# A change to a kernel

A Trainium2 kernel in raw Bass. Each change is traced through the code before it is run; then its result is given, and at the end why.

## The inputs

From the reference program:

~~~python
D_MODEL = 1024
BATCH = 1
SEQ = 512
DEPTH = 2
DEC_BATCH = 1
DEC_SEQ = 32
PAST_LEN = 128
CHUNK = 64
Q_BLOCK = 128
HEAD_DIM = 64
ROPE_THETA = 10000.0
NORM_EPS = 1e-6
A_HEADS = 6
IDX_HEADS = 4
IDX_DIM = 64
TOPK_MAX = 256
B_HEADS = 6
FORGET_BIAS_INIT = 3.0
POOL_WINDOWS = (2, 4, 8, 16)
POOL_GROUPS = 4
POOL_GROUP_DIM = 64
POOL_WIDTH = POOL_GROUPS * POOL_GROUP_DIM
POOL_HIST = max(POOL_WINDOWS) - 1
D_FF = 2816
N_EXPERTS = 8
TOP_K_EXPERTS = 2
D_FF_EXPERT = 1408
N_DENSE = (DEPTH + 1) // 2
N_MOE = DEPTH // 2
IN_SIZES = (A_HEADS * HEAD_DIM, HEAD_DIM, HEAD_DIM, IDX_HEADS * IDX_DIM, IDX_HEADS, IDX_DIM,
            B_HEADS * HEAD_DIM, B_HEADS * HEAD_DIM, B_HEADS * HEAD_DIM, B_HEADS, POOL_WIDTH, 3 * D_MODEL)
IN_SPLITS = tuple(int(v) for v in np.cumsum(IN_SIZES)[:-1])
N_IN = int(sum(IN_SIZES))
kernel_name = 'hybrid_streaming_encoder_step'
~~~

The reference program's inputs, by name, type and shape:

~~~text
x_prompt: float32 [1, 512, 1024]
x_sample: float32 [1, 32, 1024]
cache_a_kvi: float32 [2, 1, 128, 3, 64]
cache_b_kv: float32 [2, 1, 128, 2, 6, 64]
cache_b_logf: float32 [2, 1, 128, 6]
state_c_pool: float32 [2, 1, 15, 256]
c_prompt: float32 [1, 1024]
c_sample: float32 [1, 1024]
ada_w: float32 [2, 1024, 6144]
ada_b: float32 [2, 6144]
norm_mix_g: float32 [2, 1024]
w_in: float32 [2, 1024, 5322]
b_forget: float32 [2, 6]
pool_w: float32 [2, 4, 64, 64]
pool_scale: float32 [2, 256]
w_br_a: float32 [2, 384, 1024]
w_br_b: float32 [2, 384, 1024]
w_br_c: float32 [2, 256, 1024]
w_out: float32 [2, 1024, 1024]
norm_ffn_g: float32 [2, 1024]
ffn_w_gate: float32 [1, 1024, 2816]
ffn_w_up: float32 [1, 1024, 2816]
ffn_w_down: float32 [1, 2816, 1024]
moe_router_w: float32 [1, 1024, 8]
moe_router_b: float32 [1, 8]
moe_w_gate: float32 [1, 8, 1024, 1408]
moe_w_up: float32 [1, 8, 1024, 1408]
moe_w_down: float32 [1, 8, 1408, 1024]
final_norm_g: float32 [1024]
~~~

## The kernel

This version passes the check below. Parts that the changes do not touch are left out, as marked.

~~~python
import numpy as np
import concourse.bass as bass
from concourse import mybir
from concourse.alu_op_type import AluOpType as ALU
from contextlib import ExitStack
FP = mybir.dt.float32
BF = mybir.dt.bfloat16
FR = mybir.dt.float32r
ACT = mybir.ActivationFunctionType
AX = mybir.AxisListType
ds = bass.ds
P = 128
D = 1024
KD = D // P
SEQ, DEC, PAST = 512, 32, 128
# ... lines 16 to 19 left out
SAMPLE = TILES - 1
HD = 64
AH = BH = 6
# ... lines 23 to 27 left out
FEXP = 1408
FLO = 6
FB = FEXP // P
HALVES = 2
# ... lines 32 to 39 left out
AQ, AK, AV, IQ = 0, 384, 448, 512
IW, IK = 768, 772
BQ, BK, BV = 836, 1220, 1604
BF_, CU, GL = 1988, 1994, 2250
# ... lines 44 to 50 left out
NSLOT = 4
SLOT = 2048
# ... lines 53 to 55 left out
ROWS = [P, P, P, P, DEC]
MOFF = [0, 128, 384, 768, 1280]
MTOT = 1440
KEYS = SEQ + PAST + DEC
KCOL = [0, 0, 0, 0, SEQ]
# ... lines 61 to 64 left out
class Ring:
    def __init__(self):
        self.n = {"begun": 0, "split": 0}
        self.fills, self.last, self.plan = [0] * NSLOT, [None] * NSLOT, {}
    def phase(self, name, iters, dmas, kind="begun", slots=NSLOT):
        n, per, after, own, before = len(dmas), [0] * NSLOT, [], [], []
# ... lines 71 to 85 left out
    def slot(self, name, j):
# ... lines 87 to 91 left out
    def full(self, name, it, j):
        _, _, fills, per, after, _, _, _, slots = self.plan[name]
        return (it * per[j % slots] + (fills[j % slots] + after[j])) * 16
    def value(self, kind, index):
        return index + 2 if kind == "begun" else index * 2 + 2
    def free(self, name, it, j, late=0):
        kind, first, _, _, _, n, own, before, slots = self.plan[name]
        if j >= slots:
            return [(kind, self.value(kind, it * n + (first + j - slots + late)))]
# ... lines 101 to 106 left out
class Chain:
    def __init__(self, eng, sem):
        self.eng, self.sem, self.base, self.k = eng, sem, 0, 0
    def link(self, ins):
        self.k += 1
        ins.then_inc(self.sem, 1)
        self.eng.wait_ge(self.sem, self.base + self.k)
    def enter(self, it, start, per):
        self.total = self.base + self.k
        self.base, self.k, self.per = (it - start) * per + self.total, 0, per
    def after_loop(self, iters, per):
        self.base, self.k = iters * per + self.total, 0
    def leave(self, iters):
        assert self.k == self.per, (self.k, self.per)
        self.base, self.k = self.total + iters * self.per, 0
def encoder_step(nc, t_in, t_out):
    ring = Ring()
    for L in range(DEPTH):
        ring.phase(("ada", L), 6, [1] * 4)
        ring.phase(("z", L), ZITER, [1] * ZBODY)
        ring.phase(("gates", L), GITER, [1] * GBODY, slots=2)
# ... lines 128 to 132 left out
    with ctx:
# ... lines 134 to 137 left out
        place = {"next": start}
        def sb(name, shape, dt=FP, over=None):
            n = int(np.prod(shape[1:])) * (2 if dt == BF else 4)
            n += -n % 32
            if over is None:
                at = place["next"]
                place["next"] += n
                assert place["next"] <= start + size, name
            else:
                at, room = place[over]
                assert n <= room, name
            place[name] = (at, n)
            return nc.alloc_sbuf_tensor_at(name, shape, dt, offset=at)
# ... lines 151 to 156 left out
        slots = sb("slots", [P, NSLOT, SLOT])
        oT = sb("oT", [P, KD, NTOK])
        qk = sb("qk", [P, 1760])
        pp = sb("pp", [P, 2, 2, 512])
        amask = sb("amask", [P, MTOT], BF)
        cmask = sb("cmask", [P, P], BF)
        ident = sb("ident", [P, P])
        identb = sb("identb", [P, P], BF)
        ones = sb("ones", [P, P])
        tri = sb("tri", [P, P])
        cs = sb("cs", [P, TILES, 2, 32])
        past = sb("past", [P, 966])
        vecT = sb("vecT", [P, DEPTH, V_ROWS])
        csil = sb("csil", [P, KD, 2])
        mod = sb("mod", [P, 48, 2])
        scl = sb("scl", [P, 2, KD, 2])
# ... lines 173 to 178 stand in the diff
        iota = sb("iota", [P, CAP + 2], over="amask")
        etab = sb("etab", [P, MAX_PASS + 1], mybir.dt.int32, over="cmask")
        m8 = sb("m8", [P, 8])
        stat = sb("stat", [P, 4])
        nmax = sb("nmax", [P, 12])
        rsum = sb("rsum", [P, 2, AH])
        rinv = sb("rinv", [P, 2, AH])
        hR = sb("hR", [P, 2, KD, NTOK], FR, over="z")
        hidR = sb("hidR", [P, 2, FB, NTOK], FR, over="gT")
        wR = sb("wR", [P, 2, 2, KD * P], FR, over="hT")
        hL = sb("hL", [P, KD, NTOK], FR, over="hT")
        gates_at = place["gT"][0]
        place["gT_last"] = (gates_at + 2 * KD * NTOK * 4, KD * NTOK * 4)
        hH = sb("hH", [P, KD, NTOK], FR, over="gT_last")
# ... lines 193 to 198 stand in the diff
            place["_piece"] = (g_at["next"], g_at["end"] - g_at["next"])
            t = sb(name, shape, dt, over="_piece")
            g_at["next"] = place[name][0] + place[name][1]
            return t
        hg = over_gates("hg", [P, KD, 2, CAP], FR)
        hidE = over_gates("hidE", [P, FB, 2, CAP], FR)
        w_extra = over_gates("w_extra", [P, 2, KD * P], FR)
        pick = over_gates("pick", [P, TILES, CAP], FR)
        pickT = over_gates("pickT", [CH, 2, NTOK], FR)
        yR = over_gates("yR", [CH, 2, 2, 2, P], FR)
        yT = over_gates("yT", [P, 2, CAP], FP)
        w_pp = sb("w_pp", [P, 2, KD * P], FR, over="pp")
        wE = [wR[:, 0], wR[:, 1], w_extra[:, :, :], w_pp[:, :, :]]
# ... lines 212 to 222 left out
        ikT = qk[:, 2 * NTOK:2 * NTOK + KEYS]
# ... lines 224 to 229 left out
        bkT = hTf[:, 3 * NTOK:3 * NTOK + 3 * KEYS].rearrange("p (b n) -> p b n", b=3)
        akT = hTf[:, 3 * NTOK + 3 * KEYS:3 * NTOK + 4 * KEYS]
        probs = [pp[:, 0, i, :] for i in range(2)]
        probsT = [pp[:, 1, i, :] for i in range(2)]
# ... lines 234 to 257 left out
        ps = ctx.enter_context(nc.psum_tensor("ps", [P, 8, 512], FP))
# ... lines 259 to 268 left out
        pw_high, pw_split = sem("pw_high"), sem("pw_split")
# ... lines 270 to 302 left out
        cum_ready, cum_evac = sem("cum_ready"), sem("cum_evac")
        pm_ready, pm_evac, po_ready, po_evac = sem("pm_ready"), sem("pm_evac"), sem("po_ready"), sem("po_evac")
        at_ready, at_evac_act, at_evac_dve = sem("at_ready"), sem("at_evac_act"), sem("at_evac_dve")
        s_ready, mx_ready, p_ready = sem("s_ready"), sem("mx_ready"), sem("p_ready")
        pt_ready, pt_evac, pv_done = sem("pt_ready"), sem("pt_evac"), sem("pv_done")
        o_evac, ot_ready, ot_evac = sem("o_evac"), sem("ot_ready"), sem("ot_evac")
# ... lines 309 to 316 left out
        act_chain, dve_chain = sem("act_chain"), sem("dve_chain")
        NZ = ZITER * ZBODY * TILES
        NATT = TILES * 2 * AH
        NTM = TILES * 2
        def xu(L, stage):
            base = sum(KD * (1 + HALVES) for l in range(L))
            return base + {"start": 0, "out": KD, "ffn": KD * (1 + HALVES)}[stage]
        fexp_base = [0, HALVES]
        items = [(t, m, h) for t in (SAMPLE, 0, 1, 2, 3) for m in range(2) for h in range(AH)]
        def key_blocks(t):
            if t == SAMPLE:
                return [(0, PAST, "past"), (PAST, DEC, SAMPLE)]
            return [(s * P, P, s) for s in range(t + 1)]
# ... lines 330 to 351 left out
        def _(sp):
            sp.dma_start(xin[:, 0:SAMPLE, :], t_in["x_prompt"][0].rearrange("(t p) d -> p t d", p=P)).then_inc(x_loaded, 16)
            sp.dma_start(xin[0:DEC, SAMPLE, :], t_in["x_sample"][0]).then_inc(x_loaded, 16)
            def fill(name, it, j, pieces, late=0):
                for kind, value in ring.free(name, it, j, late):
                    sp.wait_ge(block_begun if kind == "begun" else w_split, value)
                for dst, src in pieces:
                    sp.dma_start(dst, src).then_inc(slot_full[ring.slot(name, j)], 16)
            def cols(j, w, n=NSLOT):
                return slots[:, j % n, 0:KD * w].rearrange("p (k n) -> p k n", k=KD)
            for L in range(DEPTH):
# ... lines 363 to 393 left out
                def ffn_fill(it, e=None, blocks=range(FB + KD)):
                    for j in blocks:
                        slot = slots[:, j % NSLOT, :]
# ... lines 397 to 405 left out
                        else:
                            d0 = (j - FB) * P
                            dst = slot[:, 0:FB * P].rearrange("p (f n) -> p f n", f=FB)
                            if L == 0:
                                src = t_in["ffn_w_down"][0, ds(it * FEXP, FEXP)].rearrange("(f p) n -> p f n", p=P)
                            else:
                                src = t_in["moe_w_down"][0, ds(e, 1)].rearrange("e (f p) n -> p (e f) n", p=P)
# ... lines 413 to 425 left out
            sp.dma_start(t_out["y_sample"][0], xin[0:DEC, SAMPLE, :]).then_inc(y_sent, 16)
# ... lines 427 to 429 left out
        def _(pool):
            G = nc.gpsimd
            for L in range(DEPTH):
                for r, n, src in ((V_ADAB, 48, t_in["ada_b"][L]), (V_NMIX, 8, t_in["norm_mix_g"][L]),
# ... lines 434 to 436 left out
                    pool.dma_start(vrow[r:r + n, L, :], src.rearrange("(r n) -> r n", n=P)).then_inc(vrow_loaded, 16)
            for dst, src in ((ident, "c_ident"), (tri, "c_tri")):
                pool.dma_start(dst[:, :], t_in[src]).then_inc(consts_loaded, 16)
# ... lines 440 to 444 left out
            for L in range(DEPTH):
                if L:
                    pool.wait_ge(ot_evac, L * NTM)
                pool.dma_start(past[:, 0:192], t_in["cache_a_kvi"][L, 0].rearrange("t c d -> t (c d)")).then_inc(past_loaded, 16)
                pool.dma_start(past[:, 192:960], t_in["cache_b_kv"][L, 0].rearrange("t c h d -> t (c h d)")).then_inc(past_loaded, 16)
                pool.dma_start(past[:, 960:966], t_in["cache_b_logf"][L, 0]).then_inc(past_loaded, 16)
                pool.dma_start(poolm, t_in["c_pool"]).then_inc(pool_mats_loaded, 16)
                def low(name, it, j):
                    high, low_part, w = proj_parts(name, j)
                    raw = slots[:, ring.slot(name, j), 0:KD * w]
                    for half in range(2):
                        c = slice(half * 4 * w, (half + 1) * 4 * w)
                        pool.wait_ge(pw_high, proj_halves(name, it, j) + half)
                        G.tensor_tensor(low_part[:, c], raw[:, c], high[:, c].bitcast(FP), ALU.subtract).then_inc(pw_split, 1)
# ... lines 459 to 465 left out
                for pre, zz, nt in (("p", z[:, 0:SAMPLE, :], SEQ), ("s", z[0:DEC, SAMPLE:TILES, :], DEC)):
# ... lines 467 to 473 left out
                    pool.dma_start(rows("b_kv_" + pre).rearrange("(t p) c h d -> p t (c h d)", p=p),
                                   zz[:, :, BK:BK + 2 * BH * HD]).then_inc(outs_done, 16)
# ... lines 476 to 490 left out
            pool.wait_ge(ot_evac, DEPTH * NTM)
# ... lines 492 to 494 left out
            with pool.Fori(0, passes) as it:
                pool.wait_ge(gc_evac, it + 1)
                for f in range(FB):
                    pool.wait_ge(sg_ready, it * FB + (2 * FB + f + 1))
                    G.tensor_tensor(sge[f % 2], sge[f % 2], gcomp, ALU.mult).then_inc(e_gated, 1)
# ... lines 500 to 503 left out
        def _(pe):
            mm = nc.tensor.matmul
# ... lines 506 to 544 left out
            for L in range(DEPTH):
# ... lines 546 to 566 left out
                with pe.Fori(0, ZITER) as it:
                    for j in range(ZBODY):
                        wh, wl, _ = proj_parts(("z", L), j)
# ... lines 570 to 586 left out
                nc.tensor.transpose(ps[0:HD, 5, 0:P], past[:, 128:192], ident[:, :]).then_inc(ti_ready, 1)
# ... lines 588 to 596 left out
                for t in range(1, TILES):
                    for h in range(IH):
# ... lines 599 to 601 left out
                        mm(ps[0:ROWS[t], q % 4, 0:KW[t]], iqT[p0:p0 + HD, h // 2, tok(t)],
                           ikT[p0:p0 + HD, KCOL[t]:KCOL[t] + KW[t]], start=True, stop=True).then_inc(is_ready, 1)
                        q += 1
                pe.wait_ge(is_relu, 16 * (L + 1))
                def gate_blocks(it, h_high):
                    for j in range(GBODY):
                        wh, wl, _ = proj_parts(("gates", L), j)
                        for f in range(2):
# ... lines 610 to 612 left out
                            for k in range(KD):
# ... lines 614 to 616 left out
                                for a in range(2):
                                    n = slice(a * HALF, (a + 1) * HALF)
                                    for i, (h, w) in enumerate(((h_high, wh), (h_high, wl), (hL, wh))):
                                        last = mm(ps[:, 2 * (g % 4) + a, 0:HALF], w[:, c], h[:, k, n],
# ... lines 621 to 631 left out
                for t in range(SAMPLE):
                    for s in range(t + 1):
                        mm(ps[0:BH, 6, t * P:(t + 1) * P], logf[:, s, :], (tri if s == t else ones)[:, :],
                           start=(s == 0), stop=(s == t))
                plf = past[:, 960:966]
                mm(ps[0:BH, 7, 0:PAST], plf, tri[:, :], start=True, stop=True)
                mm(ps[0:BH, 7, PAST:PAST + DEC], plf, ones[:, 0:DEC], start=True, stop=False)
                mm(ps[0:BH, 7, PAST:PAST + DEC], logf[:, SAMPLE, :], tri[:, 0:DEC], start=False, stop=True)\
# ... lines 640 to 642 left out
                for t in range(TILES):
                    r = ROWS[t]
                    for g in range(4):
                        c0 = CU + g * HD
                        o = ps[0:HD, t, g * P:g * P + r]
                        if t == SAMPLE:
                            mm(o, hist[:, g * HD:(g + 1) * HD], poolm[0:HIST, 3, P + g * DEC:P + (g + 1) * DEC],
                               start=True, stop=False)
                            last = mm(o, z[0:DEC, t, c0:c0 + HD], poolm[0:DEC, 3, g * DEC:(g + 1) * DEC],
                                      start=False, stop=True)
                            continue
                        last = mm(o, z[:, t, c0:c0 + HD], poolm[:, 1 if t == 0 else 0, g * P:(g + 1) * P],
                                  start=True, stop=(t == 0))
                        if t:
                            last = mm(o, z[:, t - 1, c0:c0 + HD], poolm[:, 2, g * P:(g + 1) * P],
                                      start=False, stop=True)
                    last.then_inc(pm_ready, 1)
                for t in range(TILES):
                    r = ROWS[t]
# ... lines 662 to 664 left out
                    for pr in range(2):
                        for i in range(2):
                            g = 2 * pr + i
                            last = mm(ps[:, 5, pr * P:pr * P + r], poolw[:, g, :], pooled[:, g * P:g * P + r],
# ... lines 669 to 671 left out
                pe.wait_ge(cum_evac, L + 1)
                for i, (kind, t) in enumerate(at_groups):
# ... lines 674 to 679 left out
                    if kind == "past":
                        nc.tensor.transpose(ps[0:HD, b, 0:P], past[:, 0:HD], ident[:, :])
                        src = [past[:, 192 + q * P:192 + (q + 1) * P] for q in range(3)]
                        first, r = 1, P
                    else:
                        r = ROWS[t]
                        c0 = {"a": AQ, "bq": BQ, "bk": BK}[kind]
                        src = [z[0:r, t, c0 + q * P:c0 + (q + 1) * P] for q in range(3)]
                        first = 0
                        if kind == "a":
                            nc.tensor.transpose(ps[0:HD, b, 3 * P:3 * P + r], z[0:r, t, AK:AK + HD], ident[0:r, 0:r])
                    for q, s in enumerate(src):
                        last = nc.tensor.transpose(ps[:, b, (first + q) * P:(first + q) * P + r], s, ident[0:r, 0:r])
                    last.then_inc(at_ready, 1)
                pe.wait_ge(at_evac_act, N_AT_ACT * (L + 1))
                pe.wait_ge(at_evac_dve, N_AT_DVE * (L + 1))
# ... lines 696 to 702 stand in the diff
                        if i >= 3:
                            pe.wait_ge(p_ready, base + i - 2)
                        p0 = (h % 2) * HD
                        qT, kT = (aqT[p0:p0 + HD, h // 2], akT[p0:p0 + HD, :]) if m == 0 else \
# ... lines 707 to 748 stand in the diff
                        pe.wait_ge(o_evac, NTM * L + tm + 1)
                        if tm:
                            pe.wait_ge(ot_evac, NTM * L + tm)
                        r = ROWS[t]
                        c = BQ if m else AQ
                        for q in range(3):
                            last = nc.tensor.transpose(ps[:, 7, q * P:q * P + r], z[0:r, t, c + q * P:c + (q + 1) * P],
                                                       ident[0:r, 0:r])
                        last.then_inc(ot_ready, 1)
                pe.wait_ge(ot_evac, NTM * (L + 1))
                with pe.Fori(0, 2) as it:
                    for j in range(2):
                        landed(("branch", L), it, j)
                        w = slots[:, j, :].rearrange("p (k n) -> p k n", k=KD)
                        for f in range(2):
                            for i, (a, b) in enumerate(((0, 3), (3, 6), (6, 8))):
# ... lines 765 to 772 left out
                with pe.Fori(0, 2) as it:
                    pe.wait_ge(m_ready, KD * (L + 1))
                    for j in range(2):
                        landed(("out", L), it, j)
                        w = slots[:, j, :].rearrange("p (k n) -> p k n", k=KD)
# ... lines 778 to 787 left out
                if L == 1:
                    for t in range(TILES):
                        for k in range(KD):
                            last = mm(ps[0:ROWS[t], 4, t * NEXP:(t + 1) * NEXP], hT[:, k, tok(t)], rw[:, k, :],
                                      start=(k == 0), stop=(k == KD - 1))
                    last.then_inc(rl_ready, 1)
                    for i in range(2 * TILES):
# ... lines 795 to 797 left out
                        for q in range(4):
                            last = nc.tensor.transpose(ps[0:ROWS[t], i % 4, q * P:(q + 1) * P], hT[:, 4 * g + q, tok(t)],
                                                       ident[:, :])
                        last.then_inc(ht_ready, 1)
                    pe.wait_ge(sel_ready, 1)
                    for t in range(TILES):
                        for q in range(t + 1):
                            mm(ps[:, 5, t * NEXP:(t + 1) * NEXP], (tri if q == t else ones)[:, :], rt[3][:, q, :],
                               start=(q == 0), stop=(q == t))
                    for t in range(TILES):
                        last = mm(ps[:, 5, TILES * NEXP:(TILES + 1) * NEXP], ones[:, :], rt[3][:, t, :],
# ... lines 809 to 811 left out
                    for t in range(TILES):
                        bank, c0 = (6, t * P) if t < SAMPLE else (7, 0)
                        last = nc.tensor.transpose(ps[0:NEXP, bank, c0:c0 + ROWS[t]], rowno[0:ROWS[t], t, :],
                                                   ident[0:ROWS[t], 0:ROWS[t]])
# ... lines 816 to 818 left out
                    for e in range(NEXP):
                        if e >= 2:
                            pe.wait_ge(gb_evac, e - 1)
                        for h in range(2):
                            last = mm(ps[:, 2 * (e % 2) + h, 0:HALF], ident[0:NEXP, e:e + 1].to_broadcast([NEXP, P]),
# ... lines 824 to 962 left out
        def _(act):
# ... lines 964 to 998 left out
            for L in range(DEPTH):
                def proj_high(name, it, j):
                    high, _, w = proj_parts(name, j)
                    raw = slots[:, ring.slot(name, j), 0:KD * w]
                    act.wait_ge(slot_full[ring.slot(name, j)], ring.full(name, it, j))
# ... lines 1004 to 1014 left out
                def z_blocks(it):
                    for j in range(ZBODY):
                        for t in range(TILES):
                            act.wait_ge(z_ready, it * (ZBODY * TILES) + (NZ * L + j * TILES + t + 1))
                            A(z[0:ROWS[t], t, ds(it * (ZBODY * ZB) + j * ZB, ZB)], ps[0:ROWS[t], t, 0:ZB], ACT.Copy)\
# ... lines 1020 to 1034 left out
                A(ikT[0:HD, SEQ:SEQ + PAST], ps[0:HD, 5, 0:P], ACT.Copy)
                A(ikT[HD:P, SEQ:SEQ + PAST], ps[0:HD, 5, 0:P], ACT.Copy).then_inc(ti_evac, 1)
                for t in range(TILES):
                    act.wait_ge(ti_ready, 6 * L + t + 2)
                    A(iqT[:, :, tok(t)], ps[:, t, 0:256].rearrange("p (b n) -> p b n", b=2)[:, :, 0:ROWS[t]], ACT.Copy)
                    A(ikT[0:HD, keycol(t)], ps[0:HD, t, 256:256 + ROWS[t]], ACT.Copy)
                    A(ikT[HD:P, keycol(t)], ps[0:HD, t, 256:256 + ROWS[t]], ACT.Copy).then_inc(ti_evac, 1)
                q = 0
                for t in range(1, TILES):
                    for h in range(IH):
# ... lines 1045 to 1047 left out
                        A(rel[q % 2][0:ROWS[t], 0:KW[t]], ps[0:ROWS[t], q % 4, 0:KW[t]], ACT.Relu).then_inc(is_relu, 1)
# ... lines 1049 to 1063 left out
                for i, (kind, t) in enumerate(at_groups):
# ... lines 1065 to 1067 left out
                    src = ps[:, i % 8, :].rearrange("p (q n) -> p q n", q=4)[:, :, 0:ROWS[t]]
                    if kind == "a":
                        A(aqT[:, :, tok(t)], src[:, 0:3, :], ACT.Copy, scale=HD ** -0.5)
                        A(akT[0:HD, keycol(t)], src[0:HD, 3, :], ACT.Copy)
                        A(akT[HD:P, keycol(t)], src[0:HD, 3, :], ACT.Copy).then_inc(at_evac_act, 1)
                    else:
                        A(bkT[:, :, keycol(t)], src[:, 0:3, :], ACT.Copy).then_inc(at_evac_act, 1)
                base = NATT * L
                def ot_copy(j):
                    t, m, h = items[j]
                    tm = j // AH
                    act.wait_ge(ot_ready, NTM * L + tm + 1)
                    A(oT[:, 3 * m:3 * m + 3, tok(t)],
                      ps[:, 7, 0:384].rearrange("p (q n) -> p q n", q=3)[:, :, 0:ROWS[t]], ACT.Copy).then_inc(ot_evac, 1)
                for i in range(NATT):
                    t, m, h = items[i]
                    r, w = ROWS[t], KW[t]
                    tm = i // AH
                    act.wait_ge(mx_ready, base + i + 1)
                    if i >= 2:
                        act.wait_ge(pt_ready, base + i - 1)
                    if h == 0 and tm >= 2:
# ... lines 1090 to 1097 stand in the diff
                     lambda k, s: mod[:, M_SH2 + k, s:s + 1], 0)
                if L == 1:
                    act.wait_ge(rexp_in, 1)
                    A(rt[5], rt[5], ACT.Exp).then_inc(rexp_out, 1)
                    for i in range(2 * TILES):
                        t, g = i // 2, i % 2
                        act.wait_ge(ht_ready, i + 1)
                        if t == SAMPLE:
                            act.wait_ge(tokpad, 1)
                        A(hTok[0:ROWS[t], 0, t, g * 512:(g + 1) * 512], ps[0:ROWS[t], i % 4, :], ACT.Copy)\
                            .then_inc(htok_high, 1)
                    act.wait_ge(gt_ready, 1)
                    A(rowT[:, 0:SEQ], ps[0:NEXP, 6, :], ACT.Copy)
                    A(rowT[:, SEQ:NTOK], ps[0:NEXP, 7, 0:DEC], ACT.Copy).then_inc(gt_evac, 1)
# ... lines 1112 to 1126 left out
                    def high(n, j, w):
# ... lines 1128 to 1135 left out
                        c0 = w * (KD * P if j < FB else FLO * P)
                        A(wE[u % NWB][:, 0, 0:size], slots[:, j % NSLOT, c0:c0 + size], ACT.Copy).then_inc(w_high, 1)
# ... lines 1138 to 1191 left out
                with act.Fori(0, HALVES) as it:
                    n0 = fexp_base[L]
                    nb = FB + KD
                    def high(j, w):
# ... lines 1196 to 1202 left out
                        c0 = w * (KD * P if j < FB else FLO * P)
                        A(wR[:, w, 0, 0:n], slots[:, j % NSLOT, c0:c0 + n], ACT.Copy).then_inc(w_high, 1)
# ... lines 1205 to 1216 left out
            for i in range(2 * TILES):
                t, g = i // 2, i % 2
                act.wait_ge(y_ready, i + 1)
                A(xin[0:ROWS[t], t, g * 512:(g + 1) * 512], ps[0:ROWS[t], i % 8, :], ACT.Copy).then_inc(y_evac, 1)
        @block.vector
        def _(dve):
            ch = Chain(dve, dve_chain)
            V = nc.vector
            V.memset(ones[:, :], 1.0).then_inc(memsets, 1)
            ch.link(V.memset(amask[:, 0:P], 0.0))
            ch.link(V.memset(amask[0:HD, HD:P], NEG))
            ch.link(V.memset(logf[:, :, :], 0.0))
            ch.link(V.memset(lft[:, :, :, :], 0.0))
# ... lines 1230 to 1235 stand in the diff
            def stats(n):
                v, s, r, t = (oT[:, i, :] for i in range(4))
                dve.wait_ge(ms_ready, n + 1)
                V.tensor_scalar(halves(v), pair(0), 1.0 / D, NORM_EPS, ALU.mult, ALU.add).then_inc(v_ready, 1)
                dve.wait_ge(root_ready, n + 1)
                ch.link(V.reciprocal(r, s))
                ch.link(V.tensor_tensor(t, r, r, ALU.mult))
                ch.link(V.tensor_tensor(t, t, v, ALU.mult))
                ch.link(V.tensor_scalar(t, t, -0.5, 1.5, ALU.mult, ALU.add))
                ch.link(V.tensor_tensor(r, r, t, ALU.mult))
                for k in range(KD):
                    V.tensor_tensor(hT[:, k, :], xT[:, k, :], r, ALU.mult).then_inc(normed, 1)
            for L in range(DEPTH):
                dve.wait_ge(ada_done, 24 * (L + 1))
                bias = vecT[:, L, V_ADAB:V_ADAB + 48].unsqueeze(2).to_broadcast([P, 48, 2])
                ch.link(V.tensor_tensor(mod[:, :, :], ps[:, 7, 0:96].rearrange("p (b s) -> p b s", s=2), bias, ALU.add))
                for i, (sc0, g0) in enumerate(((M_SC1, V_NMIX), (M_SC2, V_NFFN))):
                    gain = vecT[:, L, g0:g0 + KD].unsqueeze(2).to_broadcast([P, KD, 2])
                    last = V.scalar_tensor_tensor(scl[:, i], mod[:, sc0:sc0 + KD, :], 1.0, gain, ALU.add, ALU.mult)
                last.then_inc(mod_ready, 1)
                stats(2 * L)
                for k in range(KD):
                    dve.wait_ge(hh_ready, KD * L + k + 1)
                    V.tensor_tensor(hL[:, k, :], hT[:, k, :], hH[:, k, :].bitcast(FP), ALU.subtract).then_inc(hl_ready, 1)
                tmpf = oT[:, :, :].rearrange("p k n -> p (k n)")
                ropes = [6 * L]
                def rope(c0, nh):
                    for a, b, r in ((0, SAMPLE, P), (SAMPLE, TILES, DEC)):
                        n = b - a
                        v = z[0:r, a:b, c0:c0 + nh * HD].rearrange("p t (h u f) -> p t h u f", h=nh, u=2)
                        x1, x2 = v[:, :, :, 0, :], v[:, :, :, 1, :]
                        cos = cs[0:r, a:b, 0, :].unsqueeze(2).to_broadcast([r, n, nh, 32])
                        sin = cs[0:r, a:b, 1, :].unsqueeze(2).to_broadcast([r, n, nh, 32])
                        tm = [tmpf[0:r, 896 * i:896 * i + n * nh * 32].rearrange("p (t h f) -> p t h f", t=n, h=nh)
                              for i in range(3)]
                        V.tensor_tensor(tm[0], x1, cos, ALU.mult)
                        V.tensor_tensor(tm[1], x2, sin, ALU.mult)
                        ch.link(V.tensor_tensor(tm[2], x1, sin, ALU.mult))
                        V.tensor_tensor(x1, tm[0], tm[1], ALU.subtract)
                        ch.link(V.tensor_tensor(x2, x2, cos, ALU.mult))
                        V.tensor_tensor(x2, x2, tm[2], ALU.add).then_inc(rope_done, 1)
# ... lines 1277 to 1281 left out
                rope(AQ, AH + 1)
                dve.wait_ge(z_evac, NZ * L + 8 * TILES)
                for a, b, r in ((0, SAMPLE, P), (SAMPLE, TILES, DEC)):
                    bias = bfb[0:r, L, :].unsqueeze(1).to_broadcast([r, b - a, BH])
                    ch.link(V.tensor_tensor(lft[0:r, 0, a:b, :], z[0:r, a:b, BF_:BF_ + BH], bias, ALU.add))
                V.scalar_tensor_tensor(lft[:, 1], lft[:, 0], -1.0, lft[:, 0], ALU.mult, ALU.max).then_inc(lf_abs, 1)
                dve.wait_ge(lf_ln, L + 1)
                for a, b, r in ((0, SAMPLE, P), (SAMPLE, TILES, DEC)):
                    last = V.scalar_tensor_tensor(logf[0:r, a:b, :], lft[0:r, 0, a:b, :], 0.0, lft[0:r, 2, a:b, :],
                                                  ALU.min, ALU.subtract)
                last.then_inc(logf_ready, 1)
                q = 0
                for t in range(1, TILES):
                    r, w = ROWS[t], KW[t]
                    sc = score[0:r, SOFF[t]:SOFF[t] + w]
                    for h in range(IH):
                        dve.wait_ge(is_relu, 16 * L + q + 1)
                        wt = z[0:r, t, IW + h:IW + h + 1]
                        src = rel[q % 2][0:r, 0:w]
                        if h == 0:
                            last = V.tensor_scalar(sc, src, wt, None, ALU.mult)
                        else:
                            dve.wait_ge(is_acc, 16 * L + q)
                            last = V.scalar_tensor_tensor(sc, src, wt, sc, ALU.mult, ALU.add)
# ... lines 1306 to 1311 left out
                for t in range(1, TILES):
                    r, w = ROWS[t], KW[t]
# ... lines 1314 to 1318 left out
                    for _ in range(rounds):
                        ch.link(V.max(m8[0:r, :], wk))
                        ch.link(V.match_replace(wk, m8[0:r, :], wk, LOWEST))
                    ch.link(V.max(m8[0:r, :], wk))
                    kth = m8[0:r, 7:8]
                    gt, eq, rk = isgt[0:r, 0:w], iseq[0:r, 0:w], rank[0:r, 0:w]
                    V.tensor_scalar(eq, sc, kth, None, ALU.is_equal)
                    ch.link(V.tensor_scalar(gt, sc, kth, None, ALU.is_gt, ALU.add, accum_out=stat[0:r, 0:1]))
                    ch.link(V.tensor_scalar(stat[0:r, 1:2], stat[0:r, 0:1], -1.0, float(kk), ALU.mult, ALU.add))
                    ch.link(V.tensor_tensor_scan(rk, eq, eq, 0.0, ALU.add, ALU.max))
                    ch.link(V.scalar_tensor_tensor(rk, rk, stat[0:r, 1:2], eq, ALU.is_le, ALU.mult))
                    ch.link(V.tensor_tensor(rk, rk, gt, ALU.add))
                    V.tensor_scalar(amask[0:r, MOFF[t]:MOFF[t] + w], rk, -NEG, NEG, ALU.mult, ALU.add).then_inc(mask_ready, 1)
# ... lines 1332 to 1340 stand in the diff
                    if t:
                        dve.wait_ge(po_ready, TILES * L + t)
                    v4 = lambda ap: ap.rearrange("p (g n) -> p g n", g=4)[:, :, 0:r]
                    V.tensor_copy(v4(pooled), v4(ps[0:HD, t, :])).then_inc(pm_evac, 1)
                    dve.wait_ge(po_ready, TILES * L + t + 1)
                    for pr in range(2):
                        last = V.tensor_scalar(oT[:, 6 + pr, tok(t)], ps[:, 5, pr * P:pr * P + r],
                                               vecT[:, L, V_PSC + pr:V_PSC + pr + 1], None, ALU.mult)
                    last.then_inc(po_evac, 1)
                for i, (kind, t) in enumerate(at_groups):
                    if at_on_act[i]:
                        continue
                    dve.wait_ge(at_ready, N_AT * L + i + 1)
                    src = ps[:, i % 8, :].rearrange("p (q n) -> p q n", q=4)
                    if kind == "past":
                        V.tensor_copy(akT[0:HD, SEQ:SEQ + PAST], src[0:HD, 0, :])
                        V.tensor_copy(akT[HD:P, SEQ:SEQ + PAST], src[0:HD, 0, :])
                        V.tensor_copy(bkT[:, :, SEQ:SEQ + PAST], src[:, 1:4, :]).then_inc(at_evac_dve, 1)
                    else:
# ... lines 1360 to 1373 stand in the diff
                        dve.wait_ge(pt_ready, base + j + 1)
                        if j >= 2:
                            dve.wait_ge(pv_done, base + j - 1)
                        nb = len(key_blocks(t))
                        src = ps[:, 3 + j % 2, 0:nb * P].rearrange("p (b n) -> p b n", b=nb)
                        dst = probsT[j % 2][:, 0:nb * P].rearrange("p (b n) -> p b n", b=nb)
                        if t == SAMPLE:
                            V.tensor_copy(dst[:, 0, 0:r], src[:, 0, 0:r])
                            last = V.tensor_copy(dst[0:DEC, 1, 0:r], src[0:DEC, 1, 0:r])
# ... lines 1383 to 1389 stand in the diff
                        dve.wait_ge(p_ready, base + j + 1)
                        ch.link(V.reciprocal(rinv[0:r, tm % 2, :], rsum[0:r, tm % 2, :]))
                        dve.wait_ge(pv_done, base + j + 1)
                        c = BQ if m else AQ
                        V.tensor_tensor(z[0:r, t, c:c + AH * HD].rearrange("p (h d) -> p h d", h=AH),
                                        ps[0:r, 5 + tm % 2, 0:AH * HD].rearrange("p (h d) -> p h d", h=AH),
                                        rinv[0:r, tm % 2, :].unsqueeze(2).to_broadcast([r, AH, HD]), ALU.mult)\
                            .then_inc(o_evac, 1)
                with dve.Fori(0, 2) as it:
                    ch.enter(it, 0, 4)
                    for d in range(4):
                        def blk(i):
                            return gT[:, ds(it * 4 + (i * KD + d), 1), :].rearrange("p e n -> p (e n)")
                        for i in range(3):
                            g = 3 * d + i
                            dve.wait_ge(b_ready, it * 12 + (24 * L + g + 1))
                            V.tensor_tensor(halves(blk(i)), pair(g % 4), halves(blk(i)), ALU.mult).then_inc(b_evac, 1)
                            dve.wait_ge(b_evac, it * 12 + (24 * L + g + 1))
                            if i == 1:
                                ch.link(V.tensor_tensor(blk(0), blk(0), blk(1), ALU.add))
                            if i == 2:
                                V.tensor_tensor(blk(0), blk(0), blk(2), ALU.add).then_inc(m_ready, 1)
                ch.leave(2)
                def residual(pr, k, gate):
                    for s, hh, a, b in ((0, 0, 0, HALF), (0, 1, HALF, SEQ), (1, 1, SEQ, NTOK)):
                        x = xT[:, k, a:b]
                        last = V.scalar_tensor_tensor(x, ps[:, 2 * pr + hh, a - hh * HALF:b - hh * HALF],
                                                      mod[:, gate + k, s:s + 1], x, ALU.mult, ALU.add)
# ... lines 1418 to 1424 left out
                for k in range(KD if L == 0 else 0):
                    dve.wait_ge(h_ready, KD * (2 * L + 1) + k + 1)
                    ch.link(V.tensor_copy(hR[:, 0, k, :], hT[:, k, :]))
                    V.tensor_tensor(hR[:, 1, k, :], hT[:, k, :], hR[:, 0, k, :].bitcast(FP), ALU.subtract)\
                        .then_inc(h_split, 1)
                if L == 1:
# ... lines 1431 to 1435 left out
                    for a, b, r in ((0, SAMPLE, P), (SAMPLE, TILES, DEC)):
                        ch.link(V.tensor_tensor(lg[0:r, a:b, :],
                                                ps[0:r, 4, a * NEXP:b * NEXP].rearrange("p (t e) -> p t e", e=NEXP),
                                                rb[0:r, :].unsqueeze(1).to_broadcast([r, b - a, NEXP]), ALU.add))
# ... lines 1440 to 1442 left out
                    first = pre[:, :, 0:1].to_broadcast([P, TILES, NEXP])
                    second = pre[:, :, 1:2].to_broadcast([P, TILES, NEXP])
                    V.tensor_tensor(ex, lg, first, ALU.subtract).then_inc(rexp_in, 1)
                    V.tensor_tensor(gt, lg, second, ALU.is_gt)
                    ch.link(V.tensor_tensor(eq, lg, second, ALU.is_equal))
                    for t in range(TILES):
                        last = V.tensor_tensor_scan(rk[:, t, :], eq[:, t, :], eq[:, t, :], 0.0, ALU.add, ALU.max)
                    ch.link(last)
                    ch.link(V.tensor_reduce(c2[:, :, 0:1], gt, AX.X, ALU.add))
                    ch.link(V.tensor_tensor(rk, rk, c2[:, :, 0:1].to_broadcast([P, TILES, NEXP]), ALU.add))
                    ch.link(V.scalar_tensor_tensor(rk, rk, 2.0, eq, ALU.is_le, ALU.mult))
                    ch.link(V.tensor_tensor(rk, rk, gt, ALU.add))
                    dve.wait_ge(rexp_out, 1)
                    ch.link(V.tensor_tensor(ex, ex, rk, ALU.mult))
                    ch.link(V.tensor_reduce(c2[:, :, 0:1], ex, AX.X, ALU.add))
                    ch.link(V.reciprocal(c2[:, :, 1:2], c2[:, :, 0:1]))
                    ch.link(V.tensor_tensor(ga, ex, c2[:, :, 1:2].to_broadcast([P, TILES, NEXP]), ALU.mult))
                    for a, b in ((DEC, 2 * DEC), (2 * DEC, P)):
# ... lines 1461 to 1463 left out
                    for i in range(2 * TILES):
                        t, g = i // 2, i % 2
                        dve.wait_ge(htok_high, i + 1)
                        r, c = ROWS[t], slice(g * 512, (g + 1) * 512)
                        V.tensor_tensor(hTok[0:r, 1, t, c], ps[0:r, i % 4, :], hTok[0:r, 0, t, c].bitcast(FP), ALU.subtract)\
                            .then_inc(htok_ready, 1)
                    dve.wait_ge(cnt_ready, 1)
                    ch.link(V.scalar_tensor_tensor(rowno, ps[:, 5, 0:TILES * NEXP].rearrange("p (t e) -> p t e", t=TILES),
                                                   9999.0, rk, ALU.add, ALU.mult))
                    V.tensor_scalar(rowno, rowno, -10000.0, None, ALU.add).then_inc(gate_ready, 1)
# ... lines 1474 to 1506 left out
                    def low(n, j, w):
# ... lines 1508 to 1510 left out
                        c0 = w * (KD * P if j < FB else FLO * P)
                        V.tensor_tensor(wE[u % NWB][:, 1, 0:size], slots[:, j % NSLOT, c0:c0 + size],
                                        wE[u % NWB][:, 0, 0:size].bitcast(FP), ALU.subtract).then_inc(w_split, 1)
                    for j, w in ((1, 0), (1, 1), (0, 0), (0, 1)):
                        low(0, j, w)
                    with dve.Fori(0, passes) as it:
# ... lines 1517 to 1519 left out
                        def gate_sum(f):
                            dve.wait_ge(g_half, it * FB + (f + 1))
                            V.tensor_tensor(gsum[f % 2], ps[:, f % 2, 0:CAP], gsum[f % 2], ALU.add).then_inc(gsum_ready, 1)
                        def hidden(f):
                            dve.wait_ge(u_half, it * FB + (f + 1))
                            V.tensor_tensor(usum, ps[:, 2 + f % 2, 0:CAP], usum, ALU.add).then_inc(usum_ready, 1)
# ... lines 1526 to 1529 left out
                            V.tensor_tensor(hide[f % 2], usum, sge[f % 2], ALU.mult).then_inc(hid_ready32, 1)
                        def y_sum(d):
                            dve.wait_ge(y_half, it * KD + (d + 1))
                            V.tensor_tensor(yT[:, d % 2, :], ps[:, d % 2, 0:CAP], yT[:, d % 2, :], ALU.add).then_inc(yc_ready, 1)
                        def y_low(d):
                            dve.wait_ge(y_high, it * KD + (d + 1))
                            V.tensor_tensor(yR[:, d % 2, 1, :, :], ps[0:CH, 2 + d % 2, 0:2 * P].rearrange("p (c n) -> p c n", c=2),
                                            yR[:, d % 2, 0, :, :].bitcast(FP), ALU.subtract).then_inc(y_split, 1)
# ... lines 1538 to 1569 left out
                with dve.Fori(0, HALVES) as it:
# ... lines 1571 to 1574 left out
                    def low(j, w):
                        dve.wait_ge(w_high, it * units + (n0 * units + 2 * j + w + 1))
                        n = KD * P if j < FB else (FLO if w == 0 else FB - FLO) * P
                        c0 = w * (KD * P if j < FB else FLO * P)
                        V.tensor_tensor(wR[:, w, 1, 0:n], slots[:, j % NSLOT, c0:c0 + n], wR[:, w, 0, 0:n].bitcast(FP),
                                        ALU.subtract).then_inc(w_split, 1)
# ... lines 1581 to 1614 left out
def constants():
    ident = np.eye(P, dtype=np.float32)
# ... lines 1617 to 1639 left out
def kernel(**inputs):
# ... lines 1641 to 1645 left out
    for name in INPUTS + list(consts):
        a = np.ascontiguousarray(consts[name] if name in consts else inputs[name])
        arrays["in_" + name] = a
        t_in[name] = nc.dram_tensor("in_" + name, a.shape, FP, kind="ExternalInput").ap()
# ... lines 1650 to 1654 left out
~~~

## The check

Each version is built for the chip and then run in the instruction-level simulator with its race detector on. The run must end, and the outputs must be finite and agree with the reference within bounds. A version can fail by a data race, a semaphore race, a deadlock, NaN or inf, wrong values, a read of memory that it has not written, or a refusal by the build. The simulator fills memory that was never written with NaN and refuses most reads of bytes that still belong to an earlier tile.

## Change 1, to the kernel above

~~~diff
--- before.py
+++ after.py
@@ -173,6 +173,7 @@
         negcum = sb("negcum", [BH, KEYS])
         logf = sb("logf", [P, TILES, BH])
         lft = sb("lft", [P, 3, TILES, BH])
+        sel = sb("sel", [P, BH], BF)
         bfb = sb("bfb", [P, DEPTH, BH])
         rb = sb("rb", [P, NEXP])
         rw = sb("rw", [P, KD, NEXP])
@@ -193,6 +194,10 @@
         hH2 = sb("hH2", [P, KD, NTOK], FR, over="oT")
         wz = sb("wz", [P, ZBODY, KD * ZB], FR, over="gT")
         slotsR = sb("slotsR", [P, NSLOT, SLOT], FR, over="slots")
+        for i in (2, 3):
+            place[f"slot{i}"] = (place["slots"][0] + i * SLOT * 4, SLOT * 4)
+        negcum3 = sb("negcum3", [3 * 32, KEYS], BF, over="slot2")
+        negpart = sb("negpart", [BH, KEYS], BF, over="slot3")
         hTok = sb("hTok", [P, 2, TILES, D], FR, over="z")
         g_at = {"next": place["gT"][0], "end": sum(place["gT"])}
         def over_gates(name, shape, dt):
@@ -696,7 +701,39 @@
                 pe.wait_ge(mask_ready, 4 * (L + 1))
                 pe.wait_ge(identb_ready, 1)
                 base = NATT * L
-                for i in range(NATT + 4):
+                def transposes(j):
+                    t, m, h = items[j]
+                    pe.wait_ge(p_ready, base + j + 1)
+                    if j >= 2:
+                        pe.wait_ge(pt_evac, base + j - 1)
+                    r = ROWS[t]
+                    for b, (c0, kr, _) in enumerate(key_blocks(t)):
+                        last = nc.tensor.transpose(ps[0:kr, 3 + j % 2, b * P:b * P + r],
+                                                   probs[j % 2][0:r, c0:c0 + kr], ident[0:r, 0:r])
+                        if b == len(key_blocks(t)) - 1:
+                            last.then_inc(pt_ready, 1)
+                        yield
+                def values(j):
+                    t, m, h = items[j]
+                    tm = j // AH
+                    pe.wait_ge(pt_evac, base + j + 1)
+                    if h == 0 and tm >= 2:
+                        pe.wait_ge(o_evac, NTM * L + tm - 1)
+                    blocks = key_blocks(t)
+                    for b, (c0, kr, src) in enumerate(blocks):
+                        if src == "past":
+                            v = past[:, HD:2 * HD] if m == 0 else past[:, 576 + h * HD:576 + (h + 1) * HD]
+                        else:
+                            c = AV if m == 0 else BV + h * HD
+                            v = z[0:kr, src, c:c + HD]
+                        last = mm(ps[0:ROWS[t], 5 + tm % 2, h * HD:(h + 1) * HD], probsT[j % 2][0:kr, b * P:b * P + ROWS[t]],
+                                  v, start=(b == 0), stop=(b == len(blocks) - 1))
+                        if b == len(blocks) - 1:
+                            last.then_inc(pv_done, 1)
+                        yield
+                for i in range(NATT + 5):
+                    trans = transposes(i - 2) if 0 <= i - 2 < NATT else iter(())
+                    vals = values(i - 3) if 0 <= i - 3 < NATT else iter(())
                     if i < NATT:
                         t, m, h = items[i]
                         r, w = ROWS[t], KW[t]
@@ -707,42 +744,19 @@
                                  (bqT[p0:p0 + HD, h // 2], bkT[p0:p0 + HD, h // 2])
                         out = ps[0:r, i % 3, 0:w]
                         mm(out, qT[:, tok(t)], kT[:, KCOL[t]:KCOL[t] + w], start=True, stop=False)
+                        next(trans, None)
                         if m == 0:
                             last = mm(out, identb[0:r, 0:r], amask[0:r, MOFF[t]:MOFF[t] + w], start=False, stop=True)
                         else:
-                            mm(out, ident[0:BH, h:h + 1].to_broadcast([BH, r]), negcum[:, KCOL[t]:KCOL[t] + w],
+                            mm(out, sel[0:3 * 32, h:h + 1].to_broadcast([3 * 32, r]), negcum3[:, KCOL[t]:KCOL[t] + w],
                                start=False, stop=False)
+                            next(trans, None)
                             last = mm(ps[0:r, i % 3, w - r:w], identb[0:r, 0:r], cmask[0:r, 0:r], start=False, stop=True)
                         last.then_inc(s_ready, 1)
-                    j = i - 1
-                    if 0 <= j < NATT:
-                        t, m, h = items[j]
-                        pe.wait_ge(p_ready, base + j + 1)
-                        if j >= 2:
-                            pe.wait_ge(pt_evac, base + j - 1)
-                        r = ROWS[t]
-                        for b, (c0, kr, _) in enumerate(key_blocks(t)):
-                            last = nc.tensor.transpose(ps[0:kr, 3 + j % 2, b * P:b * P + r],
-                                                       probs[j % 2][0:r, c0:c0 + kr], ident[0:r, 0:r])
-                        last.then_inc(pt_ready, 1)
-                    j = i - 2
-                    if 0 <= j < NATT:
-                        t, m, h = items[j]
-                        tm = j // AH
-                        pe.wait_ge(pt_evac, base + j + 1)
-                        if h == 0 and tm >= 2:
-                            pe.wait_ge(o_evac, NTM * L + tm - 1)
-                        blocks = key_blocks(t)
-                        for b, (c0, kr, src) in enumerate(blocks):
-                            if src == "past":
-                                v = past[:, HD:2 * HD] if m == 0 else past[:, 576 + h * HD:576 + (h + 1) * HD]
-                            else:
-                                c = AV if m == 0 else BV + h * HD
-                                v = z[0:kr, src, c:c + HD]
-                            last = mm(ps[0:ROWS[t], 5 + tm % 2, h * HD:(h + 1) * HD], probsT[j % 2][0:kr, b * P:b * P + ROWS[t]],
-                                      v, start=(b == 0), stop=(b == len(blocks) - 1))
-                        last.then_inc(pv_done, 1)
-                    j = i - 3
+                    for _ in range(4):
+                        next(trans, None)
+                        next(vals, None)
+                    j = i - 4
                     if 0 <= j < NATT and j % AH == AH - 1:
                         t, m, h = items[j]
                         tm = j // AH
@@ -1090,8 +1104,8 @@
                         act.wait_ge(o_evac, NTM * L + tm - 1)
                     A(probs[i % 2][0:r, 0:w], ps[0:r, i % 3, 0:w], ACT.Exp, bias=nmax[0:r, i % 12:i % 12 + 1],
                       accum_out=rsum[0:r, tm % 2, h:h + 1]).then_inc(p_ready, 1)
-                    if i >= 4 and (i - 4) % AH == AH - 1:
-                        ot_copy(i - 4)
+                    if i >= 5 and (i - 5) % AH == AH - 1:
+                        ot_copy(i - 5)
                 ot_copy(NATT - 1)
                 squares(2 * L + 1, xu(L, "start"))
                 norm(2 * L + 1, lambda k, s: scl[:, 1, k, s:s + 1],
@@ -1230,6 +1244,8 @@
             dve.wait_ge(consts_loaded, 96)
             ch.link(V.tensor_tensor(score[:, 0:P], tri[:, :], ident[:, :], ALU.subtract))
             ch.link(V.tensor_scalar(cmask[:, :], score[:, 0:P], NEG, None, ALU.mult))
+            ch.link(V.tensor_tensor(sel[:, :], ident[:, 0:BH], ident[:, 32:32 + BH], ALU.add))
+            ch.link(V.tensor_tensor(sel[:, :], sel[:, :], ident[:, 64:64 + BH], ALU.add))
             V.tensor_copy(identb[:, :], ident[:, :]).then_inc(identb_ready, 1)
             dve.wait_ge(vt_ready, 1)
             V.tensor_copy(vecT[:, :, :], ps[:, 0:2, 0:V_ROWS]).then_inc(vt_evac, 1)
@@ -1332,9 +1348,17 @@
                     dve.wait_ge(mask_ready, 4 * L + t)
                 for k in range(KD):
                     V.tensor_copy(hH2[:, k, :], hH[:, k, :].bitcast(FP)).then_inc(hh_moved, 1)
+                ch.link(V.memset(negcum3[:, :], 0.0))
                 dve.wait_ge(cum_ready, L + 1)
                 V.tensor_scalar(negcum[:, 0:SEQ], ps[0:BH, 6, :], -1.0, None, ALU.mult)
-                V.tensor_scalar(negcum[:, SEQ:KEYS], ps[0:BH, 7, 0:PAST + DEC], -1.0, None, ALU.mult).then_inc(cum_evac, 1)
+                ch.link(V.tensor_scalar(negcum[:, SEQ:KEYS], ps[0:BH, 7, 0:PAST + DEC], -1.0, None, ALU.mult))
+                for i in range(3):
+                    ch.link(V.tensor_copy(negpart[:, :], negcum[:, :]))
+                    last = V.tensor_copy(negcum3[32 * i:32 * i + BH, :], negpart[:, :])
+                    if i < 2:
+                        ch.link(last)
+                        ch.link(V.tensor_tensor(negcum[:, :], negcum[:, :], negpart[:, :], ALU.subtract))
+                last.then_inc(cum_evac, 1)
                 for t in range(TILES):
                     r = ROWS[t]
                     dve.wait_ge(pm_ready, TILES * L + t + 1)
@@ -1360,14 +1384,14 @@
                         V.tensor_scalar(bqT[:, :, tok(t)], src[:, 0:3, 0:ROWS[t]], HD ** -0.5, None, ALU.mult)\
                             .then_inc(at_evac_dve, 1)
                 base = NATT * L
-                for i in range(NATT + 2):
+                for i in range(NATT + 3):
                     if i < NATT:
                         t, m, h = items[i]
                         r = ROWS[t]
                         dve.wait_ge(s_ready, base + i + 1)
                         V.tensor_reduce(nmax[0:r, i % 12:i % 12 + 1], ps[0:r, i % 3, 0:KW[t]], AX.X, ALU.max, negate=True)\
                             .then_inc(mx_ready, 1)
-                    j = i - 1
+                    j = i - 2
                     if 0 <= j < NATT:
                         t, m, h = items[j]
                         r = ROWS[t]
@@ -1383,7 +1407,7 @@
                         else:
                             last = V.tensor_copy(dst, src)
                         last.then_inc(pt_evac, 1)
-                    j = i - 2
+                    j = i - 3
                     if 0 <= j < NATT and j % AH == AH - 1:
                         t, m, h = items[j]
                         r, tm = ROWS[t], j // AH
~~~

### Trace

1. The hunks in order.
 - `sel` is a new bf16 [128, 6] tile, 12 bytes padded to 32 per partition.
 - `negcum3` (bf16 [96, 672], 1344 bytes) is laid over ring slot 2, and `negpart` (bf16 [6, 672]) over ring slot 3.
 - PE attention: transposes and value matmuls become generators, lagging 2 and 3 items. The output transposes lag 4, and the bias matmul reads `sel` and `negcum3`.
 - ACT: `ot_copy` lags 5.
 - DVE setup: two adds build `sel`.
 - DVE per layer: a memset of `negcum3`, then a three-part split of `negcum`, with `cum_evac` moved to the last copy.
 - DVE attention: the `probsT` copy lags 2 and the normalisation lags 3.

2. `sel`. Row p holds 1 in column h when p is h, 32+h or 64+h, because the three identity slices are added. Both adds are linked, and both precede `V.tensor_copy(identb...).then_inc(identb_ready, 1)`. PE runs `pe.wait_ge(identb_ready, 1)` before attention. The values 0 and 1 are exact in bf16. This closes.

3. The bias matmul. The stationary operand is `sel[0:96, h:h+1]` broadcast to r columns and the moving operand is `negcum3[:, KCOL[t]:KCOL[t]+w]`. Both are bf16 over partitions 0 to 95, and w is at most 512. Rows outside h, 32+h and 64+h meet a zero weight, so they must be finite, hence the memset. Three bf16 parts carry about 24 bits, so the numerics are sound. The copies go from partition 0 to partitions 0, 32 and 64 with one SBUF input. The subtract has both inputs at partition 0, so the two-quadrant hazard of the Trainium skill's VectorE page does not arise.

4. PE yields. A transpose generator has at most 4 blocks (t = 3). A trip advances it 1 or 2 times inside the score group and 4 times after it, so it always finishes. The value generator gets 4 advances for at most 4 blocks. Each increment sits before its block's `yield`, so it is emitted. The group in bank i%3 stays open while transposes go to banks 3 and 4; value groups in banks 5 and 6 are open one at a time. The Trainium skill's PSUM page makes a start flag clear only its own bank, so no partial sum is lost.

5. Could the lags deadlock?
 - Trip 0: PE issues s(0), DVE reduces it, ACT exponentiates.
 - Trip 2: `transposes(0)` waits for `p_ready` base+1, which needs only item 0. DVE trip 2 then waits for `pt_ready` base+1, given by PE trip 2.
 - Trip 15: `values(12)` waits for `pt_evac` base+13 (DVE trip 14) and for the `o_evac` of item 5 (DVE trip 8).
 - DVE trip 8 needs `pv_done` base+6, given by PE trip 8. That trip needs `pt_evac` base+6 from DVE trip 7.
 - ACT exp(i) needs `pt_ready` base+i-1, given by PE trip i after s(i) is issued.

 No cycle appears.

6. Ends. NATT is 60. PE range 65 reaches `transposes(59)` at 61, `values(59)` at 62 and output transposes of 59 at 63. DVE range 63 copies item 59 at 61 and normalises at 62. ACT copies item 53 at trip 58, and the last one after the loop. At ACT trip 58 `ot_ready` comes from PE trip 57. All counts match.

7. Buffers under the longer lag. exp(i) overwrites `probs[i % 2]` after transposes(i-2). Copy j overwrites `probsT[j % 2]` after `pv_done` base+j-1, that is values(j-2). Transposes j reuse a bank after copy j-2. `rsum[tm % 2]` is guarded by `o_evac`. These close.

8. Slots 2 and 3. Who uses these bytes, and until when? The phase `ring.phase(("gates", L), GITER, [1] * GBODY, slots=2)` fills only slots 0 and 1. Each gate block is nevertheless split: Pool computes `low_part` from `raw` and `high`, so every block needs a second buffer beside its raw slot. A gate block has two 128-column halves, so each buffer is KD·256 = 2048 words, one full slot.

9. Where are the gate high parts? `proj_parts` is left out, so its return is not printed. The z phase has `wz` over `gT`, but gates produce `gT`, and `hT` holds `hL`, which the same matmuls read. The tile `slotsR` is the FR view of all four slots. The restriction to two raw slots together with this view places the second operand of gate blocks in slots 2 and 3. This is inference from the printed sizes and overlays, though a strong one.

10. When are those reads over? `gate_blocks(it, h_high)` takes the high hidden state as an argument. `hH` lies over `gT_last`, the final third of the gate output (blocks 16 to 23), and DVE moves it to `hH2`, raising `hh_moved`. The move exists so that the last gate blocks can read `hH2` while `gT_last` is overwritten. Hence gate matmuls still run after the move. PE passes through the gate blocks before the cumulative-sum matmuls that lead to `cum_ready`.

11. What orders the new memset? The DVE lines are:
 `V.tensor_copy(hH2[:, k, :], ...).then_inc(hh_moved, 1)`
 `ch.link(V.memset(negcum3[:, :], 0.0))`
 `dve.wait_ge(cum_ready, L + 1)`
 The memset comes before the wait for `cum_ready`. Preceding DVE waits concern `is_relu`, the score chain and `mask_ready`, which do not show the gates finished. So at L = 0 the memset writes bytes 0 to 1343 of slot 2 on partitions 0 to 95 while ACT's high-part writes, Pool's subtract and PE's weight reads of the remaining gate blocks are still due there. No semaphore holds the memset behind them.

12. Could the DVE be late enough that it does not matter? The last gate blocks need `hh_moved`, and the memset follows that move directly on the same queue, so it falls early in their run at the latest. Even a lucky schedule leaves the accesses unordered. A high-part write landing later would also replace the zeros in `negcum3`.

13. The remaining writes. `negpart` and the `negcum3` rows are written after `cum_ready`, which follows the gate matmuls on PE, and PE matmuls complete in program order. Those writes close. Later fills: branch and out blocks use `slots[:, j, :]` with j in 0 and 1. The exact ring waits of the feed-forward fills are left out; the printed part shows no earlier conflict.

14. Weighing. The rescheduled attention holds together in counts and banks. The fault is the memset of a borrowed slot one line above the wait that would show the gate phase finished. It is met in the first layer. The forecast is an unordered SBUF access between the DVE memset and gate-weight accesses, resting on the inferred use of slots 2 and 3.

Verdict before the run: it fails with a data race (chance of passing: 13 in 100).

### Result

The version failed with a data race.

~~~text
RaceCondition: Single-core race (core 0)
WRITE(negcum3_91) without proper synchronization with prior op READ(slotsR_90) which is Pool instruction #76, but this WRITE is only synchronized with Pool instructions through #49.
Prior Instruction I-969 :  PL TensorTensor wait:S[pw_high]>=R[Pool_tmp_966] out=[dt.float32r@slotsR_90_set+2048:[[8192, 128], [1, 1024]]] in=[dt.float32@slots_53_set+2048:[[8192, 128], [1, 1024]], dt.float32@slotsR_90_set+4096:[[8192, 128], [1, 1024]]] op=AluOpType.subtract  update:S[pw_split]++1
Current Instruction I-12504 : DVE Memset out=[dt.uint32@negcum3_91_set:[[336, 96], [1, 336]]] mode=Const constant=0  update:S[dve_chain]++1
~~~

## Trying a fix

Step 11 found this fault. I-12504 is its memset of `negcum3`, from 0 in slot 2; Pool's #76, I-969, reads the high part at `slotsR`+4096, slot 2's first word. The memset is ordered through #49 only. It needs the `cum_ready` wait first.

~~~diff
--- before.py
+++ after.py
@@ -1349,6 +1349,6 @@
                 for k in range(KD):
                     V.tensor_copy(hH2[:, k, :], hH[:, k, :].bitcast(FP)).then_inc(hh_moved, 1)
+                dve.wait_ge(cum_ready, L + 1)
                 ch.link(V.memset(negcum3[:, :], 0.0))
-                dve.wait_ge(cum_ready, L + 1)
                 V.tensor_scalar(negcum[:, 0:SEQ], ps[0:BH, 6, :], -1.0, None, ALU.mult)
                 ch.link(V.tensor_scalar(negcum[:, SEQ:KEYS], ps[0:BH, 7, 0:PAST + DEC], -1.0, None, ALU.mult))
~~~

PE reaches the cumulative sums after the gate matmuls, which likely wait for `pw_split`, so `cum_ready` should cover Pool's read and, through `pw_high`, the high writes. The chain keeps its count and the memset still precedes the row copies. No space is added. The remaining risk lies in left-out ring waits for later fills of slots 2 and 3, or in a hidden numerical fault; passing is likely. Chance of passing: 86 in 100.

The patched version passed the check.

The run shows that the race is gone once the wait comes before the memset; the patched version was not run on a chip. The patch cures the fault with one line's order and keeps the whole change. It gives up only the memset's overlap with the wait for `cum_ready`. That the gate matmuls wait for `pw_split` and precede the cumulative sums on PE rests on lines left out. The other writes to `negcum3` and `negpart` already followed the wait, so they needed no change.

## Why change 1 failed

An overlay's first write must be ordered after the last earlier access to its bytes under the old name; the message shows a pair without that order. Before the change `negcum` had a tile of its own, and nothing on DVE wrote into a ring slot here, so no order was needed. A chip is exposed too: the Trainium skill's overview calls unsynchronised concurrent access to the same memory a real hazard, and zeros landing early would corrupt the split.

The trace in hindsight. Steps 11 and 12 decided it; the message and the passing run bear out that nothing ordered the memset behind Pool's read. Step 9's inference, "places the second operand of gate blocks in slots 2 and 3", is borne out for slot 2: the message has the raw block in slot 1, its low part written over it in place and its high part in slot 2. What slot 3 holds is not printed. Step 11's ACT writes and "PE's weight reads" are likely racing partners, but the message names only the Pool read. Step 5's "after s(i) is issued" does not hold throughout: where item i-2 has one key block, its transpose raises `pt_ready` before the closing matmul of s(i). No cycle comes of that. The patched version settles the doubts over lags, banks and later fills for the simulator.

To carry over. When a new tile is laid over bytes that other names use, check that its writes, from the very first on and a clearing memset included, are ordered after every engine's last earlier access to those bytes under the other names.
